# A change to a kernel

A Trainium2 kernel in raw Bass. Each change is traced through the code before it is run; then its result is given, and at the end why.

## The inputs

From the reference program:

~~~python
D_MODEL = 1024
BATCH = 1
SEQ = 512
DEPTH = 1
EPS = 1e-6
D_FF = 2816
FFN_RES_WEIGHT = 0.5
CONV_DIM = D_MODEL
CONV_K = 3
GLA_HEADS = 4
GLA_DK = D_MODEL // 2 // GLA_HEADS
GLA_DV = D_MODEL // GLA_HEADS
GLA_QK = GLA_HEADS * GLA_DK
GLA_V = GLA_HEADS * GLA_DV
GATE_RANK = 16
GATE_TAU = 16.0
CHUNK = 64
IN_SIZES = (CONV_DIM, CONV_DIM, CONV_DIM, GLA_QK, GLA_QK, GLA_V, GATE_RANK, GLA_V, D_MODEL, D_MODEL)
IN_COLS = sum(IN_SIZES)
SPLIT_POINTS = tuple(int(s) for s in np.cumsum(IN_SIZES)[:-1])
GRID_W = 64
NA_HEADS = 8
NA_HEAD_DIM = 64
NA_WIDTH = NA_HEADS * NA_HEAD_DIM
NA_ROWS = 8
NA_COLS = 16
RET_HEADS = 4
RET_QK_DIM = 64
RET_V_DIM = 2 * RET_QK_DIM
RET_QK_WIDTH = RET_HEADS * RET_QK_DIM
RET_V_WIDTH = RET_HEADS * RET_V_DIM
RET_CHUNK = 128
ROPE_BASE = 10000.0
MIX_WIDTH = NA_WIDTH + RET_V_WIDTH
IN_WIDTH = 3 * NA_WIDTH + 2 * RET_QK_WIDTH + 2 * RET_V_WIDTH
D_FF_2 = 4 * D_MODEL
NEG = -1e30
F32 = jnp.float32
_drawn_inputs = setup_inputs
def setup_inputs(seed=0):
    out = dict(first_inputs(seed))
    for name, value in second_inputs(seed + 1).items():
        if name != "x":
            out[name + "_2"] = value
    return out
def setup_inputs(seed=0):
    import zlib
    import numpy as np
    out = dict(_drawn_inputs(seed))
    spreads = {}
    factors = {'norm_ffn1_g': 3.689,
     'gate_b': 3.791,
     'gla_norm_g': 8.0,
     'norm_ffn2_g': 6.05,
     'na_rpb_2': 127.178,
     'ret_norm_gain_2': 18.836,
     'norm_mix_2': 3.119,
     'norm_mlp_2': 9.711,
     'norm_final_2': 19.085}
    for name, (base, spread) in spreads.items():
        noise = np.random.default_rng([zlib.crc32(name.encode()), seed]).standard_normal(out[name].shape)
        drawn = base * np.exp(spread * noise) if base else spread * noise
        out[name] = __import__('jax').numpy.asarray(drawn.astype(out[name].dtype))
    for name, factor in factors.items():
        out[name] = (out[name] * factor).astype(out[name].dtype)
    return out
~~~

## The kernel

This version passes the check below. Parts that the changes do not touch are left out, as marked.

~~~python
from contextlib import ExitStack
import numpy as np
import concourse.bass as bass
from concourse import mybir
ALU = mybir.AluOpType
ACT = mybir.ActivationFunctionType
AX_X = mybir.AxisListType.X
F32 = mybir.dt.float32
F32R = mybir.dt.float32r
I32 = mybir.dt.int32
P = 128
T = 512
D = 1024
KT = D // P
# ... lines 15 to 17 left out
KB = 1024
# ... lines 19 to 32 left out
FG = [(0, 8), (8, 16), (16, 22)]
# ... lines 34 to 42 left out
    def add(self, ins):
        ins.then_inc(self.sem, 1)
        self.n += 1
    def wait(self):
        self.eng.wait_ge(self.sem, self.n)
JS = (7, 5)
# ... lines 49 to 55 stand in the diff
U0 = {}
BANK = []
FREE = []
EV0 = []
EVN = []
PAIR = {}
# ... lines 62 to 72 left out
def _units():
    plan = []
    def add(name, n, k0, k1, banks, pair=False):
        if pair:
            PAIR[len(plan)] = len(PAIR)
        plan.append((name, n, k0, k1, banks))
    def ffn(name, gu, dn, js):
        U0[name] = len(plan)
# ... lines 81 to 86 left out
    def rows(name, count, banks, *inputs):
        U0[name] = len(plan)
        for i in range(count):
            for w in inputs:
                add(w, i, 0, 8, banks)
    def two(name, i):
# ... lines 93 to 95 left out
        U0[name] = len(plan)
        for half in range(halves):
# ... lines 98 to 103 left out
    rows("conv", 8, 3, "w_cc", "w_cu", "w_cb")
    U0["ga"] = len(plan)
    for i in range(0, 8, 2):
        two("w_ga", i)
        add("w_oc", i, 0, 8, 7)
        add("w_oc", i + 1, 0, 8, 7)
    U0["gates"] = len(plan)
# ... lines 111 to 117 stand in the diff
    rows("rot", 2, 2, "w_rq", "w_rk")
    rows("nqk", 4, 2, "w_nq", "w_nk")
    rows("rg", 4, 2, "w_rg")
    rows("out2", 8, 7, "w_out2")
    U0["mlp"] = len(plan)
# ... lines 123 to 153 left out
    for u, (name, n, k0, k1, banks) in enumerate(plan):
# ... lines 155 to 232 left out
NU = len(_plan)
_at, _freed = _counts(_plan)
END = [(_at + i) % 7 for i in range(7)]
# ... lines 236 to 242 stand in the diff
DFIRST = [p for p in DPAIRS if p - 2 not in DPAIRS]
def group_of(p):
    return max(i for i, d in enumerate(DFIRST) if d <= p)
def blocks(u):
    name, n, k0, k1 = UNITS[u]
# ... lines 248 to 263 left out
def build(nc, dr, out):
    at = [int(nc.sbuf_base)]
    def sb(name, shape, dt=F32, off=None):
        nb = 4 * int(np.prod(shape[1:]))
        if off is None:
            off = (at[0] + 31) // 32 * 32
            at[0] = off + nb
        t = nc.alloc_sbuf_tensor_at(name, list(shape), dt, offset=off)
        return t, off
    X, _ = sb("X", [P, KT, T])
    Hhi, oHhi = sb("Hhi", [P, KT, T], F32R)
    Hlo, oHlo = sb("Hlo", [P, KT, T], F32R)
    EBD, _ = sb("EBD", [P, 4, 4, 8])
    Ahi, oAhi = sb("Ahi", [P, KT, T], F32R)
    Alo, oAlo = sb("Alo", [P, KT, T], F32R)
    RAWS, _ = sb("raw", [P, NRAW, 1024])
    WHS, _ = sb("wh", [P, NW, 1024], F32R)
    WLS, _ = sb("wl", [P, NW, 1024], F32R)
# ... lines 282 to 285 left out
    R, _ = sb("R", [P, T])
    SUM1, _ = sb("SUM1", [P, 3, T])
    SUM3, _ = sb("SUM3", [P, 3, T])
    SS, SS2 = SUM1[:, 0, :], SUM1[:, 2, :]
    TMS, _ = sb("tm", [P, NTMP, T + 8])
    TM = [TMS[:, i, :] for i in range(NTMP)]
    TMF = TMS[:, :, :].rearrange("p i n -> p (i n)")
    at[0] += 32
    vec, _ = sb("vec", [P, NVEC])
    gfm, _ = sb("gfm", [P, 8])
    ident, _ = sb("ident", [P, P])
    ones, _ = sb("ones", [P, P])
    st, _ = sb("st", [P, 8, 16])
    rt, _ = sb("rt", [P, 16])
    rt2, _ = sb("rt2", [P, 16])
    small, _ = sb("small", [P, 108])
    M = (at[0] + 31) // 32 * 32 + 128
    VT, _ = sb("VT", [P, 4, D], off=M)
    MC, _ = sb("MC", [P, KT, T], off=M)
    QR, _ = sb("QR", [P, 4, T], off=M + 16 * KB)
    KR, _ = sb("KR", [P, 4, T], off=M + 24 * KB)
    O, _ = sb("O", [P, KT, T], off=M + 16 * KB)
    MGhi, _ = sb("MGhi", [P, KT, T], F32R, off=M + 32 * KB + 64)
    QI, _ = sb("QI", [P, 4, T], off=M + 32 * KB)
    KS, _ = sb("KS", [P, 4, T], off=M + 40 * KB)
    MGlo, _ = sb("MGlo", [P, KT, T], F32R, off=M + 48 * KB + 64)
    MBF, _ = sb("MBF", [P, 8, 256], off=M)
    MThi, _ = sb("MThi", [P, 4, 4, 256], F32R, off=M + 32 * KB)
    MTlo, _ = sb("MTlo", [P, 4, 4, 256], F32R, off=M + 48 * KB)
    KST, _ = sb("KST", [P, T], off=M + 48 * KB)
    ST, _ = sb("ST", [P, T], off=M + 50 * KB)
    STATE, _ = sb("STATE", [P, 4, 256], off=M + 52 * KB)
    QO, _ = sb("QO", [P, 2, 256], off=M + 56 * KB)
    KE, _ = sb("KE", [P, 2, 256], off=M + 58 * KB)
    SCM, _ = sb("SCM", [P, T], off=M + 60 * KB)
    CAU, _ = sb("CAU", [P, T], off=M + 62 * KB)
    OT, _ = sb("OT", [P, 4, D], off=M)
    NQ, _ = sb("NQ", [P, 4, T], off=M)
    NK, _ = sb("NK", [P, 4, T], off=M + 8 * KB)
    VB, _ = sb("VB", [P, 8, T], off=M + 16 * KB)
    RB = [sb(f"RB{i}", [P, 2, BW], off=M + 32 * KB + 2304 * i)[0] for i in range(2)]
    NAM, _ = sb("NAM", [P, 3, 32], off=M + 37 * KB)
    RQ, _ = sb("RQ", [P, 2, T], off=M + 38 * KB)
    RK, _ = sb("RK", [P, 2, T], off=M + 42 * KB)
    RV, _ = sb("RV", [P, 4, T], off=M + 46 * KB)
    NV, _ = sb("NV", [P, 4, T], off=oAhi + 8 * KB)
    ROPE, _ = sb("ROPE", [P, 2, T], off=oAlo + 8 * KB)
    GD, _ = sb("GD", [P, GW], off=oAlo + 12 * KB)
    DG, _ = sb("DG", [P, 4, P], off=M + 54 * KB)
    KFB, _ = sb("KFB", [P, 2, 4, P], off=M + 56 * KB)
    RS, _ = sb("RS", [P, T], off=M + 62 * KB)
# ... lines 337 to 340 left out
    RS2, _ = sb("RS2", [P, T], off=oAlo)
    RS3, _ = sb("RS3", [P, T], off=oAlo + 2 * KB)
    PT2, _ = sb("PT2", [P, T], off=oAhi + 6 * KB)
    XF, _ = sb("XF", [P, P], off=oAlo + 15 * KB)
    XB, _ = sb("XB", [P, P], off=oAlo + 15 * KB + 512)
    YH, _ = sb("YH", [P, 4, T], off=oAhi + 8 * KB)
    BThi, _ = sb("BThi", [P, NP, 4, 256], F32R, off=M)
    BTlo, _ = sb("BTlo", [P, NP, 4, 256], F32R, off=M + 28 * KB)
# ... lines 349 to 354 stand in the diff
    BK = [PS[:, i, :] for i in range(8)]
    TA = [t[:, 0:T] for t in TM] + [SUM3[:, 0, :]]
    RT = [SS, SS2, RS[:, :]]
    G = [RQ[:, 0, :], RQ[:, 1, :], RK[:, 0, :], RK[:, 1, :]]
    RET_S = [SS2, SS, RS2[:, :], RS3[:, :]]
# ... lines 360 to 364 left out
    def f32(ap):
        return ap.bitcast(F32)
    def vc(name, i=0, n=1):
        return vec[:, VECO[name] + i:VECO[name] + i + n]
# ... lines 369 to 380 left out
    def src(u):
        name, n, k0, k1 = UNITS[u]
# ... lines 383 to 393 left out
    LEFT, RIGHT = slice(0, 256), slice(256, 512)
    def layer(u):
        return (u >= U0["glr"]) + (u >= U0["ffn2"]) + (u >= U0["mlp"])
    def sums_of(p):
        odd = PAIR[p] % 2
# ... lines 399 to 425 left out
    def sp_program(sp):
        for n in range(KT):
            sp.dma_start(X[:, n, :], dr["xt"][n]).then_inc(s[f"x{n}"], 16)
# ... lines 429 to 461 left out
    def pool_program(pool):
# ... lines 463 to 495 left out
        for t in range(4):
            pool.tensor_tensor(four(RV[:, t, :]), four(RV[:, t, :]),
                               small[:, 24 + 4 * t:28 + 4 * t].unsqueeze(2).broadcast_to([P, 4, P]),
                               ALU.subtract).then_inc(s["rvc"], 1)
# ... lines 500 to 520 left out
    def act_program(act):
        own = Own(act, s["ao"])
        def hi(u):
            if u >= NU or u == U0["glr"]:
                return
            n = 128 * blocks(u)
            act.wait_ge(s[f"raw{RSL[u]}"], RN[u])
            if WF[u] > 0:
                act.wait_ge(s["pe"], WF[u])
            act.activation(WH[WS[u]][:, 0:n], RAW[RSL[u]][:, 0:n], ACT.Copy).then_inc(s["wh"], 1)
        def pair_hi(p, k):
# ... lines 532 to 538 left out
            act.activation(split(WHF, p, k), part(p, k), ACT.Copy).then_inc(s["wh"], 1)
        def feed(u):
            if u in PAIR:
                pair_hi(u, 0)
            elif u - 1 in PAIR:
                pair_hi(u - 1, 1)
                pair_hi(u - 1, 2)
            else:
                hi(u)
        def tap(p, i):
# ... lines 549 to 552 left out
            act.activation(dst, BK[BANK[p][b]][:, LEFT], ACT.Copy).then_inc(s["tp"], 1)
        def pair_next(u, c):
            if u in PAIR:
# ... lines 556 to 565 stand in the diff
            if n > 2:
# ... lines 567 to 572 stand in the diff
            tap(p, 0)
            pair_hi(p, 4)
            tap(p, 1)
# ... lines 576 to 584 stand in the diff
            else:
                hi(v)
                hi(v + 1)
        def operands(i, kp):
            act.wait_ge(s["bf"], 4 * i + kp + 1)
            dst, blk = (MThi[:, :, kp, :], MBF[:, 0:4, :]) if i == 1 else (BThi[:, :, kp, :], BF[:, 0:NP, :])
            act.activation(dst, blk, ACT.Copy).then_inc(s["bh"], 1)
        def to_h(n, g):
            act.activation(Hhi[:, n, :], X[:, n, :], ACT.Copy, scale=g).then_inc(s["hh"], 1)
        def square(n):
            act.activation(SS if n == 0 else TA[n % 2], X[:, n, :], ACT.Square).then_inc(s["sq"], 1)
        def sums_hi(src, dst):
            act.activation(dst[:, 7, :], src, ACT.Copy).then_inc(s["sh"], 1)
        def rows(c, m, y, t):
            act.wait_ge(s["nm"], c)
            own.add(act.activation(y, m, ACT.Ln))
            own.wait()
            own.add(act.activation(y, y, ACT.Exp, scale=-0.5))
            own.wait()
            act.activation(t, y, ACT.Square).then_inc(s["na"], 1)
# ... lines 605 to 610 left out
        def ffn(f, after):
            def silu(u, j):
                act.wait_ge(s["ev"], EVN[u])
                act.activation(TA[2 + j % 2], TA[j % 2], ACT.Silu).then_inc(s["silu"], 1)
            def pair_a(j, k):
                act.wait_ge(s["ev"], EV0[GU[f, g] + 2 * k] + 4)
                act.activation(Ahi[:, k, :], TA[4 + k % 2], ACT.Copy).then_inc(s["ah"], 1)
            for g, (a, b) in enumerate(FG):
                for j in range(a, min(b, JS[f])):
                    u = GU[f, g] + 2 * (j - a)
                    kp = j - JS[f] + 5
                    if f == 0 and j == 0:
                        hi(3)
                        hi(4)
                        hi(5)
                        norm(1)
# ... lines 627 to 633 stand in the diff
                    if f == 0 and j < 3:
                        hi(6 + j)
                    elif j == JS[f] - 1:
# ... lines 637 to 643 left out
                    act.wait_ge(s["ev"], EVN[u + 1])
                    act.activation(Ahi[:, j - a, :], TA[6 + j % 2], ACT.Copy).then_inc(s["ah"], 1)
# ... lines 646 to 650 left out
                for j in range(first, b):
# ... lines 652 to 665 left out
                        pair_hi(v, 1)
                        pair_hi(v, 2)
                    else:
# ... lines 669 to 675 stand in the diff
                for n in range(KT):
                    u = DN[f, g] + n
                    if u in PAIR:
                        down_pair(u)
                    if u in PAIR or u - 1 in PAIR:
# ... lines 681 to 687 stand in the diff
        def after1(n):
            to_h(n, vc("gm", n))
            square(n)
        def after2(n):
# ... lines 692 to 695 left out
            act.activation(SS2 if n == 0 else TA[2 + n % 2], X[:, n, :], ACT.Square,
                           scale=vc("gf", n)).then_inc(s["sq"], 1)
# ... lines 698 to 705 left out
        def gla_mid(n):
# ... lines 707 to 719 left out
            elif 0 <= (n - 5) // 2 < 4:
                h = (n - 5) // 2
                act.wait_ge(s["od"], 2 * h + 1)
                act.activation(TA[5], O[:, osl(2 * h), :], ACT.Square).then_inc(s["osq"], 1)
                act.wait_ge(s["od"], 2 * h + 2)
                act.activation(TA[6], O[:, osl(2 * h + 1), :], ACT.Square).then_inc(s["osq"], 1)
                act.wait_ge(s["oss"], h + 1)
                sums_hi(TA[5], Hhi)
        def gla_end(n):
            if n % 2 == 0 and 0 <= (n - 2) // 2 < 4:
                h = (n - 2) // 2
                act.wait_ge(s["ktr"], h + 1)
                act.activation(KST[:, 0:3 * P], BK[3 if h % 2 == 0 else 5][:, 0:3 * P], ACT.Copy).then_inc(s["kstc"], 1)
        act.dma_start(RAWS[:, 0:2, 0:256], dr["w_first"][0]).then_inc(s["fd0"], 16)
        act.preload_act_table_set(LN_SET)
        for n in range(KT):
# ... lines 736 to 739 left out
            if n % 2 == 1 and n < 7:
# ... lines 741 to 743 left out
                act.activation(WHS[:, 0:2, c], RAWS[:, 0:2, c], ACT.Copy).then_inc(s["fh"], 1)
        hi(2)
        for n in range(KT):
            if n > 2:
                act.wait_ge(s["ss"], n - 2)
# ... lines 749 to 754 left out
        for i in range(8):
# ... lines 756 to 759 left out
            if i % 4 == 3:
                half = i // 4
# ... lines 762 to 776 left out
        for n in range(32):
# ... lines 778 to 782 left out
            if n >= 8:
                i, j = divmod(n - 8, 3)
                if j == 1:
                    act.wait_ge(s["ev"], EVN[u])
                    act.activation(TA[3], TM[2][:, 0:T], ACT.Copy, scale=vc("cw0", i)).then_inc(s["cvy"], 1)
                if j == 2 and i < 7:
                    act.wait_ge(s["ev"], EVN[u])
                    act.activation(Hhi[:, i, :], TA[1], ACT.Copy).then_inc(s["ah"], 1)
# ... lines 791 to 797 left out
        def second_left(p, func, second):
            act.wait_ge(s["pe"], PEN[p][6])
            act.activation(second[:, LEFT], BK[BANK[p][0]][:, LEFT], func, scale=-1.0).then_inc(s["tz"], 1)
# ... lines 801 to 804 left out
        for i in range(0, 8, 2):
# ... lines 806 to 810 left out
            if i == 0:
                act.wait_ge(s["ev"], EVN[p - 1])
                act.activation(Hhi[:, 7, :], TA[1], ACT.Copy).then_inc(s["ah"], 1)
# ... lines 814 to 821 left out
        for k, (name, i) in enumerate(GATES):
# ... lines 823 to 832 left out
            def gated_hi(r):
                act.wait_ge(s["rgm"], r + 1)
                act.activation(Hhi[:, r, :], TA[5 + r % 2 * 2], ACT.Copy).then_inc(s["ah"], 1)
# ... lines 836 to 851 left out
            elif i > 0:
                act.wait_ge(s["rgm"], i)
            first_row(p, func, first, second)
        second_left(p, func, second)
        for i in range(8):
# ... lines 857 to 868 stand in the diff
        act.dma_start(ROPE[:, :, :], dr["rope"]).then_inc(s["rope"], 16)
        act.dma_start(NAM[:, :, :], dr["nam"]).then_inc(s["nam"], 16)
        for i in range(4):
            u = U0["nv"] + i
            hi(u + 2)
# ... lines 874 to 876 left out
            if i == 3:
                act.wait_ge(s["rt"], 2)
                for t in range(4):
# ... lines 880 to 883 left out
                    act.activation(NV[:, t, :], BK[3 + t][:, :], ACT.Copy, scale=rt[:, t:t + 1]).then_inc(s["nvt"], 1)
        act.preload_act_table_set(LN_SET)
        act.activation(L1, vc("dec", 0, 16), ACT.Exp).then_inc(s["lga"], 1)
# ... lines 887 to 917 left out
        def ret_kv(h):
            kv = four(BK[RB_KV[h]][:, :])
            act.wait_ge(s["rkv"], (1, 2, 4, 3)[h])
            act.activation(SFB[h][0:64, 1, :], kv[0:64, 0, :], ACT.Copy).then_inc(s["rkc"], 1)
            act.activation(SFB[h][64:P, 2, :], kv[64:P, 3, :], ACT.Copy).then_inc(s["rkc"], 1)
        def ret_o(h):
# ... lines 924 to 927 left out
            act.activation(YH[:, h, :], BK[RB_O[h]][:, :], ACT.Copy).then_inc(s["roa"], 1)
            act.activation(RT[RT_Q[h]], BK[RB_O[h]][:, :], ACT.Square).then_inc(s["roa"], 1)
# ... lines 930 to 937 left out
        def na_t(p):
            act.wait_ge(s["nat"], p + 1)
            act.activation(PT[p % 3], BK[5][:, :], ACT.Copy).then_inc(s["ntc"], 1)
# ... lines 941 to 1121 left out
    def dve_program(dve):
        own = Own(dve, s["vo"])
        def lo(u):
            if u >= NU:
                return
            if u == U0["glr"]:
                dve.wait_ge(s[f"raw{RSL[u]}"], RN[u])
                for i, done in enumerate(("wh", "wl")):
                    w, g = (t[:, 128 * i:128 * i + 128].rearrange("p (k n) -> p k n", k=4) for t in (RAW[RSL[u]], KST))
                    dve.tensor_tensor(g, w, vc("gm", 4 * i, 4).unsqueeze(2).broadcast_to([P, 4, 32]),
                                      ALU.mult).then_inc(s[done], 1)
                return
            n = 128 * blocks(u)
            dve.wait_ge(s["wh"], WN[u])
            dve.tensor_tensor(WL[WS[u]][:, 0:n], RAW[RSL[u]][:, 0:n], f32(WH[WS[u]][:, 0:n]),
                              ALU.subtract).then_inc(s["wl"], 1)
        def pair_lo(p, k):
            dve.wait_ge(s["wh"], WN[p][k])
            dve.tensor_tensor(split(WLF, p, k), part(p, k), f32(split(WHF, p, k)), ALU.subtract).then_inc(s["wl"], 1)
# ... lines 1141 to 1155 left out
        def feed(u):
            if u in PAIR:
                total(u, 2)
                pair_lo(u, 0)
            elif u - 1 in PAIR:
                pair_lo(u - 1, 1)
                total(u - 1, 4)
                pair_lo(u - 1, 2)
            else:
                lo(u)
        def normed(i, kp):
# ... lines 1167 to 1169 left out
            elif i > 0:
                dve.wait_ge(s["wl"], WN[max(p for p in PAIR if layer(p) < i)][3])
# ... lines 1172 to 1176 left out
        def sums_of_blocks(i, kp):
            if i == 1:
                t1, t2, t3, t4, b11, b12, b21, b22 = (MBF[:, c, :] for c in range(8))
            else:
                b11, t1, t2, b21, t3, b22, t4, b12 = (BF[:, c, :] for c in range(8))
# ... lines 1182 to 1187 left out
            dve.scalar_tensor_tensor(out=t4, in0=t2, scalar=-1.0, in1=b21, op0=ALU.mult,
                                     op1=ALU.subtract).then_inc(s["bf"], 1)
        def low_blocks(i, kp):
            dve.wait_ge(s["bh"], 4 * i + kp + 1)
            if i == 1:
                dve.tensor_tensor(MTlo[:, :, kp, :], MBF[:, 0:4, :], f32(MThi[:, :, kp, :]),
                                  ALU.subtract).then_inc(s["bl"], 1)
            else:
                dve.tensor_tensor(BTlo[:, :, kp, :], BF[:, 0:NP, :], f32(BThi[:, :, kp, :]),
                                  ALU.subtract).then_inc(s["bl"], 1)
        def build(step):
# ... lines 1199 to 1201 left out
            elif what == "sums":
                sums_of_blocks(3, kp)
            else:
                low_blocks(3, kp)
        def merge(p, i, dst):
            b, c, t, kept = ((2, 3, 1, TA[0][:, LEFT]), (0, 4, 2, TA[0][:, RIGHT]), (1, 5, 3, TA[1][:, LEFT]))[i]
# ... lines 1208 to 1224 stand in the diff
            own.add(dve.tensor_tensor(left[:, 0, :], first_of(g, 2 * kp)[:, LEFT], right, ALU.subtract))
            last = dve.tensor_tensor(left[:, 1, :], middle, right, ALU.subtract)
            if kp == 3:
                last.then_inc(s["tf"], 1)
            else:
                own.add(last)
        def squares_middle(g, kp):
            t1, t2, t4 = (TF[:, kp, i, :] for i in (0, 3, 1))
            own.wait()
            own.add(dve.scalar_tensor_tensor(out=t2, in0=t1, scalar=-1.0, in1=t2, op0=ALU.mult, op1=ALU.subtract))
            own.wait()
            last = dve.scalar_tensor_tensor(out=t4, in0=t2, scalar=-1.0, in1=t4, op0=ALU.mult, op1=ALU.subtract)
            if kp == 3:
                last.then_inc(s["tf"], 1)
            else:
# ... lines 1240 to 1251 stand in the diff
            dve.wait_ge(s["pe"], PEN[p][6])
            dve.scalar_tensor_tensor(out=X[:, n, LEFT], in0=BK[BANK[p][0]][:, LEFT], scalar=-scale,
                                     in1=X[:, n, LEFT], op0=ALU.mult, op1=ALU.add).then_inc(s["ev"], 1)
        def closed(n):
            dve.wait_ge(s["sq"], 48 + n + 1)
# ... lines 1257 to 1262 stand in the diff
            if p not in DFIRST:
                down_last(p - 2, scale)
            pair_lo(p, 3)
            if lows and p in DFIRST:
                lows(2)
            pair_lo(p, 4)
            if v in PAIR:
                total(v, 2)
                pair_lo(v, 0)
            dve.wait_ge(s["ev"], EV0[p])
            merge(p, 0, TA[2][:, LEFT])
            if lows and p in DFIRST:
                lows(3)
            merge(p, 1, TA[1][:, RIGHT])
            dve.wait_ge(s["ev"], EV0[p] + 2)
            own.add(dve.scalar_tensor_tensor(out=X[:, n + 1, RIGHT], in0=TA[1][:, RIGHT], scalar=-scale,
# ... lines 1279 to 1284 stand in the diff
            else:
                lo(v)
            merge(p, 2, TA[2][:, RIGHT])
            dve.wait_ge(s["ev"], EV0[p] + 3)
            own.add(dve.scalar_tensor_tensor(out=X[:, n, :], in0=TA[2], scalar=scale, in1=X[:, n, :],
                                             op0=ALU.mult, op1=ALU.add))
            if v in PAIR:
                pair_lo(v, 2)
            else:
# ... lines 1294 to 1299 stand in the diff
            dve.wait_ge(s["hh"], base + n + 1)
            dve.scalar_tensor_tensor(out=Hlo[:, n, :], in0=X[:, n, :], scalar=g, in1=f32(Hhi[:, n, :]),
                                     op0=ALU.mult, op1=ALU.subtract).then_inc(s["hl"], 1)
        def add_square(n, sq, ss):
            dve.wait_ge(s["sq"], sq + n + 1)
            if n > 0:
                dve.wait_ge(s["ss"], ss + n - 1)
                dve.tensor_tensor(SS, SS, TA[n % 2], ALU.add).then_inc(s["ss"], 1)
        def sums_lo(n, src, hi, lo):
            dve.wait_ge(s["sh"], n)
            dve.tensor_tensor(lo[:, 7, :], src, f32(hi[:, 7, :]), ALU.subtract).then_inc(s["sl"], 1)
# ... lines 1311 to 1318 left out
        def norm(c, r, u=None):
# ... lines 1320 to 1322 left out
            newton(c, TA[6], TA[7], TA[8])(R[:, :]).then_inc(s["r"], 1)
            dve.wait_ge(s["r"], r)
        def root(c, dst, src):
            m, sq, y, t = (st[:, i, 0:4] for i in range(4))
# ... lines 1327 to 1335 left out
        def spread(r):
            dve.wait_ge(s["rrow"], r // 2)
            dve.tensor_copy(R[:, :], BK[7][:, :]).then_inc(s["r"], 1)
            dve.wait_ge(s["r"], r)
        def times_r(u, dst):
            dve.wait_ge(s["pe"], PEN[u])
            dve.tensor_tensor(dst, BK[BANK[u]][:, :], R[:, :], ALU.mult).then_inc(s["ev"], 1)
        def add_x(u, n):
            dve.wait_ge(s["pe"], PEN[u])
            dve.tensor_tensor(X[:, n, :], BK[BANK[u]][:, :], X[:, n, :], ALU.add).then_inc(s["ev"], 1)
        def h_lo(base, j, src):
            dve.wait_ge(s["ah"], base + j + 1)
            dve.tensor_tensor(Hlo[:, j, :], src, f32(Hhi[:, j, :]), ALU.subtract).then_inc(s["al"], 1)
        def a_lo(base, j, src):
            dve.wait_ge(s["ah"], base + j + 1)
            dve.tensor_tensor(Alo[:, j, :], src, f32(Ahi[:, j, :]), ALU.subtract).then_inc(s["al"], 1)
        def ffn(f, after, sums):
            def product(p, j):
# ... lines 1354 to 1360 left out
                dve.scalar_tensor_tensor(out=dst[:, LEFT], in0=BK[BANK[p][0]][:, LEFT], scalar=-1.0,
                                         in1=TA[3][:, LEFT], op0=ALU.mult, op1=ALU.mult).then_inc(s["ev"], 1)
            def turned(i):
                if i in (2, 4, 6):
                    turned_ends(i // 2 - 1)
# ... lines 1366 to 1372 stand in the diff
                    kp = j - JS[f] + 5
                    if f == 0 and j == 0:
                        lo(3)
                        lo(4)
# ... lines 1377 to 1383 stand in the diff
                        low_blocks(2 * f, kp - 1)
                    elif kp == 0:
                        normed(2 * f, kp)
                    dve.wait_ge(s["silu"], f * FT + j + 1)
                    own.add(dve.tensor_tensor(TA[4 + j % 2], TA[2 + j % 2], R[:, :], ALU.mult))
# ... lines 1389 to 1411 left out
                    dve.wait_ge(s["ev"], EVN[u + 1])
# ... lines 1413 to 1441 left out
                for n in range(KT):
# ... lines 1443 to 1448 left out
                        a_lo(38 * f + a, b - 1 - a, TA[4 + (b - 1) % 2])
                    feed(u + 2)
                    if g == 1 and n == 0:
# ... lines 1452 to 1458 stand in the diff
                    if g == 2:
                        if n > 0:
                            sums(n - 1)
                        dve.wait_ge(s["ev"], EVN[u])
                        after(n)
            sums(KT - 1)
# ... lines 1465 to 1470 left out
        def sums2(n):
            dve.wait_ge(s["sq"], 24 + 2 * n + 2)
            if n > 0:
                dve.wait_ge(s["ss"], 21 + 2 * n - 2)
                dve.tensor_tensor(SS, SS, TA[n % 2], ALU.add).then_inc(s["ss"], 1)
                dve.tensor_tensor(SS2, SS2, TA[2 + n % 2], ALU.add).then_inc(s["ss"], 1)
        def gate(h):
            z, e1, m = TA[h % 2], TA[2 + h % 2], TA[4 + h % 2]
            dve.wait_ge(s["gp"], h + 1)
            dve.tensor_scalar(z, BK[7][:, :], vc("gb", h), None, ALU.add).then_inc(s["gz"], 1)
# ... lines 1481 to 1484 left out
        def decays(h):
            b3 = chunks(KS[:, h, :])
            own.wait()
            dve.tensor_tensor(chunks(TA[0]), b3, b3[:, :, 31:32].broadcast_to([P, 8, C64]),
                              ALU.subtract).then_inc(s["dd"], 1)
            dve.tensor_tensor(chunks(TA[3]), b3[:, :, 63:64].broadcast_to([P, 8, C64]), b3,
                              ALU.subtract).then_inc(s["dd"], 1)
# ... lines 1492 to 1495 left out
        def evac_q(u, h):
# ... lines 1497 to 1501 left out
            dve.wait_ge(s["ev"], EVN[u])
# ... lines 1503 to 1505 left out
            dve.tensor_tensor(chunks(QI[:, h, :]), chunks(QR[:, h, :]),
                              EBD[:, h, 2, :].unsqueeze(2).broadcast_to([P, 8, C64]), ALU.mult).then_inc(s["qd"], 1)
        def evac_k(u, h):
# ... lines 1509 to 1515 left out
            dve.wait_ge(s["ev"], EVN[u])
# ... lines 1517 to 1568 left out
                dve.tensor_copy(TA[0], ps).then_inc(s["ev"], 1)
# ... lines 1570 to 1575 left out
                dve.tensor_tensor(u2[:, 2:T + 2], ps, TA[0], ALU.mult).then_inc(s["ev"], 1)
# ... lines 1577 to 1585 left out
                dve.tensor_tensor(TA[1], ps, TA[3], ALU.mult).then_inc(s["ev"], 1)
# ... lines 1587 to 1617 left out
                dve.tensor_tensor(KR[:, 3, :], BK[BANK[u]][:, :], R[:, :], ALU.mult).then_inc(s["ev"], 1)
# ... lines 1619 to 1669 left out
                dve.tensor_tensor(MC[:, i + r, :], BK[BANK[u]][:, :], TA[3 + r], ALU.mult).then_inc(s["ev"], 1)
# ... lines 1671 to 1714 left out
        for i in range(8):
            u = U0["og"] + i
            lo(u + 2)
            dve.wait_ge(s["pe"], PEN[u])
            dve.tensor_tensor(TA[i % 2], BK[BANK[u]][:, :], O[:, osl(i), :], ALU.mult).then_inc(s["ev"], 1)
            dve.wait_ge(s["ev"], EVN[u])
# ... lines 1721 to 1732 stand in the diff
            lo(U0["nv"] + i + 2)
            if i == 1:
                r1, r2, q, m = (rt2[:, 4 * c:4 * c + 4] for c in range(4))
# ... lines 1736 to 2047 left out
    def pe_program(pe):
        def unit(u, hi, lo, ready="", base=0, mid=None):
            halves = u + 1 in PAIR and layer(u) != 1
            nb = blocks(u)
            ps, wh, wl = BK[BANK[u]][:, :], WH[WS[u]], WL[WS[u]]
            pe.wait_ge(s["wl"], WN[u])
            if FREE[u] is not None:
                pe.wait_ge(s[FREE[u][0]], FREE[u][1])
            for k in range(nb):
                c = slice(column(u, k) * P, column(u, k) * P + P)
                if k == nb // 2 and mid:
                    mid()
                if ready and base + k >= 0:
                    pe.wait_ge(s[ready], base + k + 1)
                if halves and k == nb - 1:
                    for t in (LEFT, RIGHT):
                        pe.matmul(ps[:, t], wh[:, c], hi[:, k, t], start=False, stop=False)
                        pe.matmul(ps[:, t], wh[:, c], lo[:, k, t], start=False, stop=False)
                        last = pe.matmul(ps[:, t], wl[:, c], hi[:, k, t], start=False, stop=(t == RIGHT))
                    continue
                pe.matmul(ps, wh[:, c], hi[:, k, :], start=(k == 0), stop=False)
                pe.matmul(ps, wh[:, c], lo[:, k, :], start=False, stop=False)
                last = pe.matmul(ps, wl[:, c], hi[:, k, :], start=False, stop=(k == nb - 1))
            last.then_inc(s["pe"], 1)
        def wide(name, half, free, steps, between=None):
# ... lines 2073 to 2094 left out
        def split_sum(hi, lo):
            one = ones[:, :].bitcast(F32R)
            pe.matmul(BK[7][:, :], one, hi, start=True, stop=False)
            pe.matmul(BK[7][:, :], one, lo, start=False, stop=True).then_inc(s["nsum"], 1)
# ... lines 2099 to 2117 left out
                    if k == 7:
                        last.then_inc(s["pe"], 1)
        def block(p, c, kp):
# ... lines 2121 to 2128 stand in the diff
            if c in (0, 3, 5):
                k, half = {0: (kp, LEFT), 3: (kp + 4, LEFT), 5: (kp + 4, RIGHT)}[c]
                return Ahi[:, k, half], Alo[:, k, half]
            i = (1, 2, 4, 6).index(c)
            return MThi[:, i, kp, :], MTlo[:, i, kp, :]
        def pair(p):
            first = PREVP[p] is None or layer(PREVP[p]) < layer(p)
            for c, b in enumerate((0, 1, 0, 2, 0, 1, 0)):
                pe.wait_ge(s["wl"], WN[p][STEP[c]])
                if c in (0, 1, 3):
                    pe.wait_ge(s[FREE[p][b][0]], FREE[p][b][1])
                elif c in (2, 4):
                    pe.wait_ge(s["tp"], 3 * PAIR[p] + c - 1)
                elif c == 6:
                    pe.wait_ge(s["ev"], EV0[p] + 2)
                ps = BK[BANK[p][b]][:, LEFT]
                whi, wlo = WHP[WS[p][c]], WLP[WS[p][c]]
                new = c in (0, 1, 3)
                for kp in range(4):
                    w = slice(kp * P, kp * P + P)
                    bhi, blo = block(p, c, kp)
                    if first and c == 0:
                        pe.wait_ge(s["bl"], 4 * layer(p) + kp + 1)
                    if p in DFIRST and c == 1 and layer(p) < 3:
                        pe.wait_ge(s["tl"], 4 * group_of(p) + kp + 1)
                    elif p in DFIRST and c in (1, 2, 4, 6) and kp == 0 and layer(p) == 3:
                        pe.wait_ge(s["tl"], 4 * group_of(p) + (1, 2, 4, 6).index(c) + 1)
                    pe.matmul(ps, whi[:, w], bhi, start=(new and kp == 0), stop=False, skip_group_check=not new)
                    pe.matmul(ps, whi[:, w], blo, start=False, stop=False, skip_group_check=not new)
                    last = pe.matmul(ps, wlo[:, w], bhi, start=False, stop=(kp == 3),
                                     skip_group_check=not new)
                last.then_inc(s["pe"], 1)
        def ffn(f, ready):
            for g, (a, b) in enumerate(FG):
                for j in range(a, b):
# ... lines 2164 to 2168 left out
                    elif f == 0 and j == 1:
                        unit(u, Hhi, Hlo)
                        pe.wait_ge(s["ss"], 7)
# ... lines 2172 to 2322 left out
        for i in range(0, 8, 2):
# ... lines 2324 to 2327 left out
            else:
                unit(u + 2, Hhi, Hlo)
            unit(u + 3, Hhi, Hlo)
        for i in range(8):
            pair(U0["gates"] + 2 * i)
        unit(U0["og"], Hhi, Hlo, "al", 30)
# ... lines 2334 to 2341 stand in the diff
        def ret_k(hp):
            if hp == 0:
                pe.wait_ge(s["rot"], 2)
# ... lines 2345 to 2390 left out
        def na_s(p):
            hp = p // 4
            k3 = NK[:, hp, :].rearrange("p (r c) -> p r c", c=64)
            pe.wait_ge(s["ev"], EVN[U0["nqk"] + 2 * hp + 1])
# ... lines 2395 to 2529 left out
        pe.wait_ge(s["ex"], KT)
# ... lines 2531 to 2545 left out
        pe.wait_ge(s["ex"], KT + 1)
# ... lines 2547 to 2569 left out
def _tiles(w):
    k, n = w.shape
    return np.ascontiguousarray(w.reshape(k // P, P, n // P, P).transpose(2, 1, 0, 3))
def _mixed(t, groups):
    for k in groups:
        t[:, :, k:k + 8] = t[:, :, [k, k + 2, k + 4, k + 6, k + 1, k + 3, k + 5, k + 7]]
    return t
# ... lines 2577 to 2581 left out
def _layout(a):
# ... lines 2583 to 2587 left out
    m["w_d1"] = _mixed(_tiles(a["ffn1_w_down"][0]), [FG[1][0]])
    m["w_gu2"] = _tiles(a["ffn2_w_gu"][0])
    m["w_d2"] = _mixed(_tiles(a["ffn2_w_down"][0]), [FG[1][0]])
# ... lines 2591 to 2594 left out
    for name, n in sizes:
        part = w[:, o:o + n]
        o += n
        if name == "glr":
            part = np.concatenate([part, np.zeros((D, 32 - n), f)], axis=1)
            m["w_glr"] = np.ascontiguousarray(part.reshape(1, KT, P, 32).transpose(0, 2, 1, 3))
        else:
# ... lines 2602 to 2608 stand in the diff
        part = w[:, o:o + n]
        o += n
        m["w_" + name] = _wide(part) if name in ("nv", "rv") else _tiles(part)
    m["w_out2"] = _tiles(a["w_out_2"][0])
    m["w_up"] = _tiles(a["w_up_2"][0])
    m["w_dn"] = _mixed(_tiles(a["w_down_2"][0]), [8 * g for g in MIXED])
# ... lines 2615 to 2634 left out
def _constants():
# ... lines 2636 to 2644 left out
    for p, cb in enumerate((0, 1, 3)):
        col = 16 * cb + qj
        key = [0, 8, 24, 32][cb] + kj
        lo = np.clip(col - 8, 0, 48)
# ... lines 2649 to 2670 left out
~~~

## The check

Each version is built for the chip and then run in the instruction-level simulator with its race detector on. The run must end, and the outputs must be finite and agree with the reference within bounds. A version can fail by a data race, a semaphore race, a deadlock, NaN or inf, wrong values, a read of memory that it has not written, or a refusal by the build. The simulator fills memory that was never written with NaN and refuses most reads of bytes that still belong to an earlier tile. The race detector takes semaphore waits and drains, with what follows from them, as order. Queue order serves between TensorE's matmuls and transposes, except in the row-tile case below; on another engine it does not order a compute instruction's write after an earlier compute instruction's read, whatever the distance. It also counts as data races, when nothing orders them, two engines on one PSUM bank and 32-partition quadrant, reads included; two matmuls from different row tiles of one tiling mode into one bank and quadrant; and two Pool instructions in which different Q7 cores both read or both write the same 16 partitions, the cores being counted from each operand's start partition. A wait on an engine's compute instruction covers its earlier compute instructions. Most reads of SBUF or PSUM bytes last written under another tensor's name are refused, padding included.

## Change 1, to the kernel above

~~~diff
--- before.py
+++ after.py
@@ -49,7 +49,7 @@
 NP = 7
 STEP = (0, 1, 1, 2, 3, 3, 4)
 NS = 5
-DOWN = ("w_d1", "w_d2", "w_dn")
+DOWN = ("w_d1", "w_d2", "w_dn", "w_o")
 MIXED = (1, 2, 3)
 GATES = [(name, i) for half in (0, 4) for name in ("w_r", "w_gb") for i in (half, half + 2)]
 UNITS = []
@@ -111,7 +111,9 @@
     for name, i in GATES:
         two(name, i)
     rows("og", 8, 7, "w_og")
-    rows("o", 8, 7, "w_o")
+    U0["o"] = len(plan)
+    for n in range(KT):
+        add("w_o", n, 0, 8, 7, n in (2, 4, 6))
     ffn("ffn2", "w_gu2", "w_d2", JS[1])
     wide("nv", "w_nv", 1)
     wide("rv", "w_rv", 1)
@@ -236,7 +238,9 @@
 END_FREE = [FREE[NU - 1] if i == 0 else _freed[b] for i, b in enumerate(END)]
 def interleaved(u):
     name, n, k0, k1 = UNITS[u]
-    return name in DOWN and k1 - k0 == 8 and (k0 // 8 in MIXED if name == "w_dn" else k0 == FG[1][0])
+    if name in ("w_d1", "w_d2"):
+        return k0 == FG[1][0]
+    return name == "w_o" or name == "w_dn" and k0 // 8 in MIXED
 def column(u, k):
     return k // 2 + k % 2 * 4 if interleaved(u) else k
 DPAIRS = [p for p in sorted(PAIR) if UNITS[p][0] in DOWN]
@@ -349,6 +353,9 @@
     BF, _ = sb("BF", [P, NP + 1, 256], off=M + 56 * KB)
     THhi, _ = sb("THhi", [P, 4, 4, 256], F32R, off=oHhi + 448)
     THlo, _ = sb("THlo", [P, 4, 4, 256], F32R, off=oHlo + 448)
+    OThi, _ = sb("OThi", [P, 4, 4, 256], F32R, off=oAhi - 64)
+    OTlo, _ = sb("OTlo", [P, 4, 4, 256], F32R, off=oAlo - 64)
+    OTF, _ = sb("OTF", [P, 4, 4, 256], off=oAlo - 64)
     TF, _ = sb("TF", [P, 4, 4, 256], off=oHlo + 448)
     assert M + 64 * KB <= 229376 and M % 512 == 64, M
     PS = nc.alloc_psum_tensor("ps", [P, 8, 512], F32)
@@ -556,10 +563,11 @@
                 pair_hi(u, c)
         def turned_hi(i, kp):
             act.wait_ge(s["tf"], 4 * i + kp + 1)
-            act.activation(THhi[:, kp, :, :], TF[:, kp, :, :], ACT.Copy).then_inc(s["th"], 1)
+            hi, full = (OThi, OTF) if i == 1 else (THhi, TF)
+            act.activation(hi[:, kp, :, :], full[:, kp, :, :], ACT.Copy).then_inc(s["th"], 1)
         def squares_hi(g, c):
             i = (0, 3, 2, 1)[c]
-            act.wait_ge(s["tf"], 6 + 2 * g + 1 + (c % 2))
+            act.wait_ge(s["tf"], 10 + 2 * g + 1 + (c % 2))
             act.activation(THhi[:, :, i, :], TF[:, :, i, :], ACT.Copy).then_inc(s["th"], 1)
         def closing(n):
             act.wait_ge(s["ev"], EVN[MLP_DN[3] + n])
@@ -567,6 +575,12 @@
                 act.wait_ge(s["ss"], 42 + n - 2)
             act.activation(R[:, :] if n == 0 else TA[6 + n % 2], X[:, n, :], ACT.Square).then_inc(s["sq"], 1)
             act.activation(X[:, n, :], X[:, n, :], ACT.Copy, scale=vc("gf2", n)).then_inc(s["ex"], 1)
+        def normed_row(n):
+            act.wait_ge(s["ev"], EVN[U0["o"] + n])
+            to_h(n, vc("g2", n))
+            if n > 2:
+                act.wait_ge(s["ss"], 14 + n - 2)
+            act.activation(R[:, :] if n == 0 else TA[6 + n % 2], X[:, n, :], ACT.Square).then_inc(s["sq"], 1)
         def down_pair(p, g=0):
             v, n = p + 2, UNITS[p][1]
             pair_hi(p, 3)
@@ -576,9 +590,13 @@
             pair_next(v, 0)
             if g == 3:
                 closing(n - 2)
+            if layer(p) == 1:
+                normed_row(n - 2)
             tap(p, 2)
             if g == 3:
                 closing(n - 1)
+            if layer(p) == 1:
+                normed_row(n - 1)
             if v in PAIR:
                 pair_hi(v, 1)
                 pair_hi(v, 2)
@@ -627,7 +645,7 @@
                     elif j == 0:
                         hi(u + 2)
                         act.wait_ge(s["ss"], 21)
-                        sums_hi(SS, Ahi)
+                        sums_hi(R[:, :], Ahi)
                         hi(u + 3)
                         norm(6)
                     silu(u, j)
@@ -669,7 +687,7 @@
                         hi(v)
                         hi(v + 1)
                     if g == 1 and j - a in (4, 6):
-                        turned_hi(f, (j - a) // 2 - 2)
+                        turned_hi(2 * f, (j - a) // 2 - 2)
                     act.wait_ge(s["ev"], EV0[p] + 3)
                     act.activation(TA[3], TA[2], ACT.Silu).then_inc(s["silu"], 1)
                 pair_a(b - 1, b - 1 - a)
@@ -681,7 +699,7 @@
                         continue
                     feed(u + 2)
                     if g == 1:
-                        turned_hi(f, 2 + n)
+                        turned_hi(2 * f, 2 + n)
                     if g == 2:
                         act.wait_ge(s["ev"], EVN[u])
                         after(n)
@@ -857,12 +875,18 @@
             hi(U0["og"] + i + 2)
             act.wait_ge(s["mgm"], i + 1)
             act.activation(MGhi[:, i, :], TA[2 + i % 2], ACT.Copy).then_inc(s["mgh"], 1)
+            if i in (2, 4, 6):
+                turned_hi(1, i // 2 - 1)
         for n in range(KT):
             u = U0["o"] + n
-            hi(u + 2)
-            act.wait_ge(s["ev"], EVN[u])
-            to_h(n, vc("g2", n))
-            square(n)
+            if u in PAIR:
+                down_pair(u)
+            elif u - 1 not in PAIR:
+                if n == 0:
+                    turned_hi(1, 3)
+                feed(u + 2)
+        normed_row(6)
+        normed_row(7)
         ffn(1, after2)
         act.wait_ge(s["pe"], PEN[LAST2])
         act.dma_start(GD[:, :], dr["gd"]).then_inc(s["gd"], 16)
@@ -1208,17 +1232,17 @@
             dve.wait_ge(s["pe"], PEN[p][c])
             dve.wait_ge(s["tp"], 3 * PAIR[p] + t)
             dve.tensor_tensor(dst, BK[BANK[p][b]][:, LEFT], kept, ALU.add).then_inc(s["ev"], 1)
-        def turned_ends(kp):
-            e = TA[4][:, RIGHT].unsqueeze(1).broadcast_to([P, 2, 256])
-            two = TMF[:, 4 * (T + 8):4 * (T + 8) + 2 * (T + 264)].rearrange("p (i n) -> p i n", i=2)[:, :, LEFT]
-            own.add(dve.tensor_tensor(TF[:, kp, 0:4:2, :], two, e, ALU.subtract))
-        def turned_middle(kp):
-            t1, t2, t4 = (TF[:, kp, i, :] for i in (0, 3, 1))
-            own.wait()
-            own.add(dve.scalar_tensor_tensor(out=t2, in0=t1, scalar=-1.0, in1=TA[5][:, RIGHT], op0=ALU.mult,
+        def turned_ends(kp, full=TF, i=4):
+            e = TA[i][:, RIGHT].unsqueeze(1).broadcast_to([P, 2, 256])
+            two = TMF[:, i * (T + 8):i * (T + 8) + 2 * (T + 264)].rearrange("p (i n) -> p i n", i=2)[:, :, LEFT]
+            own.add(dve.tensor_tensor(full[:, kp, 0:4:2, :], two, e, ALU.subtract))
+        def turned_middle(kp, full=TF, odd=5):
+            t1, t2, t4 = (full[:, kp, i, :] for i in (0, 3, 1))
+            own.wait()
+            own.add(dve.scalar_tensor_tensor(out=t2, in0=t1, scalar=-1.0, in1=TA[odd][:, RIGHT], op0=ALU.mult,
                                              op1=ALU.subtract))
             own.wait()
-            dve.scalar_tensor_tensor(out=t4, in0=t2, scalar=-1.0, in1=TA[5][:, LEFT], op0=ALU.mult,
+            dve.scalar_tensor_tensor(out=t4, in0=t2, scalar=-1.0, in1=TA[odd][:, LEFT], op0=ALU.mult,
                                      op1=ALU.subtract).then_inc(s["tf"], 1)
         def squares_ends(g, kp):
             left, middle, right = TF[:, kp, 0:4:2, :], TF[:, kp, 3, :], first_of(g, 2 * kp)[:, RIGHT]
@@ -1240,12 +1264,13 @@
                 own.add(last)
         def squares_lo(g, c):
             i = (0, 3, 2, 1)[c]
-            dve.wait_ge(s["th"], 4 * (1 + g) + c + 1)
+            dve.wait_ge(s["th"], 4 * (2 + g) + c + 1)
             dve.tensor_tensor(THlo[:, :, i, :], TF[:, :, i, :], f32(THhi[:, :, i, :]),
                               ALU.subtract).then_inc(s["tl"], 1)
         def turned_lo(i, kp):
             dve.wait_ge(s["th"], 4 * i + kp + 1)
-            dve.tensor_tensor(THlo[:, kp, :, :], TF[:, kp, :, :], f32(THhi[:, kp, :, :]),
+            lo, hi, full = (OTlo, OThi, OTF) if i == 1 else (THlo, THhi, TF)
+            dve.tensor_tensor(lo[:, kp, :, :], full[:, kp, :, :], f32(hi[:, kp, :, :]),
                               ALU.subtract).then_inc(s["tl"], 1)
         def down_last(p, scale):
             n = UNITS[p][1] + 1
@@ -1257,6 +1282,12 @@
             if n > 0:
                 if n > 1:
                     dve.wait_ge(s["ss"], 42 + n - 1)
+                dve.tensor_tensor(R[:, :], R[:, :], TA[6 + n % 2], ALU.add).then_inc(s["ss"], 1)
+        def normed_row(n):
+            to_h(16, n, vc("g2", n))
+            dve.wait_ge(s["sq"], 16 + n + 1)
+            if n > 0:
+                dve.wait_ge(s["ss"], 14 + n - 1)
                 dve.tensor_tensor(R[:, :], R[:, :], TA[6 + n % 2], ALU.add).then_inc(s["ss"], 1)
         def down_pair(p, scale, lows=None, g=0):
             n, v = UNITS[p][1], p + 2
@@ -1279,6 +1310,8 @@
                                              in1=X[:, n + 1, RIGHT], op0=ALU.mult, op1=ALU.add))
             if g == 3:
                 closed(n - 2)
+            if layer(p) == 1:
+                normed_row(n - 2)
             if v in PAIR:
                 pair_lo(v, 1)
                 total(v, 4)
@@ -1294,6 +1327,8 @@
                 lo(v + 1)
             if g == 3:
                 closed(n - 1)
+            if layer(p) == 1:
+                normed_row(n - 1)
             if v not in DPAIRS:
                 down_last(p, scale)
         def to_h(base, n, g):
@@ -1366,7 +1401,7 @@
                 if i in (3, 5, 7):
                     turned_middle(i // 2 - 1)
                 if i in (5, 7):
-                    turned_lo(f, i // 2 - 2)
+                    turned_lo(2 * f, i // 2 - 2)
             for g, (a, b) in enumerate(FG):
                 for j in range(a, min(b, JS[f])):
                     u = GU[f, g] + 2 * (j - a)
@@ -1377,7 +1412,7 @@
                         norm(1, 1, 5)
                     elif j == 0:
                         lo(u + 2)
-                        sums_lo(5, SS, Ahi, Alo)
+                        sums_lo(5, R[:, :], Ahi, Alo)
                         norm(6, 3, u + 3)
                     times_r(u, TA[j % 2])
                     if kp > 0:
@@ -1452,7 +1487,7 @@
                         turned_ends(3)
                         turned_middle(3)
                     if g == 1:
-                        turned_lo(f, 2 + n)
+                        turned_lo(2 * f, 2 + n)
                     dve.wait_ge(s["pe"], PEN[u])
                     dve.scalar_tensor_tensor(out=X[:, n, :], in0=BK[BANK[u]][:, :], scalar=0.5, in1=X[:, n, :],
                                              op0=ALU.mult, op1=ALU.add).then_inc(s["ev"], 1)
@@ -1721,12 +1756,22 @@
             dve.tensor_tensor(TA[2 + i % 2], TA[i % 2], MC[:, i, :], ALU.add).then_inc(s["mgm"], 1)
             dve.wait_ge(s["mgh"], i + 1)
             dve.tensor_tensor(MGlo[:, i, :], TA[2 + i % 2], f32(MGhi[:, i, :]), ALU.subtract).then_inc(s["mgl"], 1)
+            if i % 2 == 1:
+                turned_ends(i // 2, OTF, 2)
+                turned_middle(i // 2, OTF, 3)
+            if i in (3, 5, 7):
+                turned_lo(1, i // 2 - 1)
         for n in range(KT):
             u = U0["o"] + n
-            lo(u + 2)
-            add_x(u, n)
-            to_h(16, n, vc("g2", n))
-            add_square(n, 16, 14)
+            if u in PAIR:
+                down_pair(u, 1.0)
+            elif u - 1 not in PAIR:
+                feed(u + 2)
+                if n == 0:
+                    turned_lo(1, 3)
+                add_x(u, n)
+        normed_row(6)
+        normed_row(7)
         dve.tensor_tensor(gfm[:, :], vc("gf", 0, 8), vc("gm2", 0, 8), ALU.mult).then_inc(s["gfx"], 1)
         ffn(1, after2, sums2)
         for i in range(4):
@@ -2121,8 +2166,12 @@
             if p in DPAIRS:
                 if c in (0, 3, 5):
                     k, half = {0: (2 * kp, LEFT), 3: (2 * kp + 1, LEFT), 5: (2 * kp + 1, RIGHT)}[c]
+                    if layer(p) == 1:
+                        return MGhi[:, k, half], MGlo[:, k, half]
                     return Ahi[:, k, half], Alo[:, k, half]
                 i = (1, 6, 4, 2).index(c)
+                if layer(p) == 1:
+                    return OThi[:, kp, i, :], OTlo[:, kp, i, :]
                 return THhi[:, kp, i, :], THlo[:, kp, i, :]
             if layer(p) != 1:
                 return BThi[:, c, kp, :], BTlo[:, c, kp, :]
@@ -2334,8 +2383,9 @@
         for i in range(1, 8):
             unit(U0["og"] + i, Hhi, Hlo)
         unit(U0["o"], MGhi, MGlo, "mgl", 0)
-        for n in range(1, KT):
-            unit(U0["o"] + n, MGhi, MGlo)
+        unit(U0["o"] + 1, MGhi, MGlo)
+        for n in (2, 4, 6):
+            pair(U0["o"] + n)
         ffn(1, "hl")
         wide("nv", 0, nv_free, nv_steps)
         wide("rv", 0, rv_free, rv_steps)
@@ -2602,7 +2652,7 @@
             m["w_" + name] = _wide(part) if name == "v" else _tiles(part)
     m["w_oc"] = _tiles(a["w_out_conv"][0])
     m["w_og"] = _tiles(a["w_out_gla"][0])
-    m["w_o"] = _tiles(a["w_o"][0])
+    m["w_o"] = _mixed(_tiles(a["w_o"][0]), [0])
     w = a["w_in_2"][0]
     o = 0
     for name, n in [("nq", 512), ("nk", 512), ("nv", 512), ("rq", 256), ("rk", 256), ("rv", 512), ("rg", 512)]:
~~~

### Trace

**Step 1. Hunks, in order.**
- `DOWN` gains `"w_o"`. The plan for `o` keeps 8 units of 8 blocks, with pairs at n = 2, 4, 6.
- `interleaved` now accepts `w_o`.
- `OThi` is placed at `oAhi - 64`; `OTlo` and `OTF` are placed at `oAlo - 64`, 16 KiB each.
- ACT: `turned_hi` selects buffers, `squares_hi` moves its base from 6 to 10, `normed_row` is new, `down_pair` calls it, `sums_hi` reads `R`, ffn indices become `2 * f`, and the og and o loops change.
- DVE: `turned_ends`/`turned_middle` take parameters, `squares_lo` moves to `2 + g`, `turned_lo` selects buffers, `normed_row` is new, and og and o change.
- PE: `block` gives layer 1 its own operands, and the o rows become 2 units and 3 pairs.
- Host: `w_o` is `_mixed` for group 0.

**Step 2. Weight order.** `_mixed` puts blocks [0,2,4,6,1,3,5,7] along the third axis of `_tiles`, which is k. Block 4 is therefore at position 2 and block 5 at position 6. `column` gives 4//2 + 0 = 2 and 5//2 + 4 = 6, so single rows 0 and 1 index correctly. The pairs take even blocks as one half and odd blocks as the other, and `block` uses `2 * kp` and `2 * kp + 1` of `MGhi`. These agree.

**Step 3. tf, th and tl counts.** Ffn1 gives tf 1..4, o gives 5..8, and ffn2 with `2 * f` = 2 gives 9..12. The MLP groups start at g = 1: `10 + 2 * g + 1` = 13, the first after 12. For th, `4 * (2 + g) + c + 1` = 13. On PE, `group_of` numbers d1 0, o 1, d2 2 and the MLP 3 onward, because `DFIRST` takes each pair whose p - 2 is not a down pair. Tl is awaited at 5..8, 9..12, then 13 onward. All three chains match.

**Step 4. Operands built in og.** At i = 1, TA[2] holds row 0 and TA[3] row 1. With i = 2 the view starts at 2·520 = 1040 with step 776; the second start is 1816 = 3·520 + 256, the right half of TA[3]. So slot 0 is TA2L − TA2R and slot 2 is TA3R − TA2R, the same algebra that i = 4 gave with TA[4] and TA[5]. DVE reads the tiles after `dve.wait_ge(s["mgh"], i + 1)`, and ACT's mgh follows mgm, so the DVE read after write is covered.

Is the next write of TA[2], at i = 2, ordered after these reads? Queue order would not do it. At i = 2 DVE first issues a multiply that increments ev and then waits `EVN[u]`. That wait covers the earlier instructions, including the last one of `turned_middle`, before mgm 3 writes TA[2]. TA[3] at i = 3 is covered likewise.

**Step 5. Turned handshakes.** ACT runs `turned_hi(1, 0)` at i = 2, kp 1 at i = 4, kp 2 at i = 6, and kp 3 at o n = 0. DVE produces kp 0 at i = 1, kp 1 at 3, kp 2 at 5, kp 3 at 7, and runs `turned_lo` at 3, 5, 7 and o n = 0. Each ACT wait needs an earlier DVE trip. At o n = 0 ACT does `turned_hi(1, 3)` then `feed`; DVE does `feed` then `turned_lo`. The feed wait on wh is met once ACT passes tf 8, which DVE has already given. No cycle appears.

**Step 6. Bytes under the new tensors.** `OThi` covers oAhi − 64 to oAhi + 16320. Its first 64 bytes are the tail of `EBD` (512 bytes). `OTF`/`OTlo` start where `OThi` ends, in the last 64 bytes of `Ahi`, so the two do not meet. `THlo` ends at oHlo + 16 KiB + 448, exactly where `OThi` begins. The printed EBD read is in `evac_q`, before the gates; others are left out. Gate pairs read `Ahi` and `Alo` on PE. DVE first writes `OTF` at og i = 1, after `PEN[og + 1]`, and matmuls complete in order per the Trainium skill's TensorE page, so those reads have finished. `OTlo` overwrites `OTF` only after th says ACT has read it, and nothing reads `OTF[kp]` afterwards.

**Step 7. PE pairs.** PE waited for every mgl row in unit o + 0, so c = 0 is covered. At c = 1 `tl` is awaited for each kp, 5..8; c = 2, 4 and 6 come later. `first` is false because the previous pair is a gate pair of layer 1, so no bl wait is wanted. DVE and ACT both feed o + 2 and o + 3 before entering the pair. `halves` stays false for o + 1 in layer 1, and the ordinary accumulation sequence starts at k = 0.

**Step 8. Rows and sums.** Pairs n = 2, 4, 6 give rows 0..5, and the tail calls give 6 and 7: each once. Row n needs its final left half; `down_last(p - 2)` runs at the next pair's start, and after n = 6 it runs because v is not in `DPAIRS`. ACT in pair 6 waits ev for row 4 before `tap(p, 2)`, already given by `down_last`; DVE's merge 2 comes after its row 4. No cycle there either.

Sq runs 17..24, and ss 15..21. ACT row 3 overwrites TA[7] after ss ≥ 15, which read row 1. Row 4 waits ss ≥ 16, row 2's read of TA[6]. Row 0 starts `R`; DVE reads it after sq 18. The sum at ss 21 feeds `sums_hi(R[:, :], Ahi)`, then `sums_lo`. Norm 6 rewrites `R` only after the PE sum, which needs both splits. TA[0] and TA[1] stay free for the taps.

**Step 9. Reuse after o.** `BF` and `BTlo` overlap `MGlo` and `MGhi`. DVE reaches `normed(2, 0)` after `down_last` has waited on the last `PEN[p][6]`, so PE has finished with them. `Ahi[:, 7, :]` is rewritten after ss 21, which also follows that wait. `Hhi` rows are written after ev of o rows, past all og matmuls. The -1.0 and 1.0 scalings give X + product.

**Step 10. What cannot be seen.** The bodies of `_counts`, `total`, the waits in `tap`, and the raw slot plan are left out. The printed lines key them on `PAIR`, which is updated, and the layout of two singles followed by three pairs matches the group 1 rows.

**Step 11. Weighing.** No printed line yields a fault. The riskiest access is the DVE write of `OTF` over `Alo`, closed by `dve.wait_ge(s["pe"], PEN[u])` in og; next is the TA[2]/TA[3] reuse, closed by the ev wait. The forecast is a pass, with the remaining risk in the left-out counting code and EBD readers.

Verdict before the run: it passes the check (chance of passing: 79 in 100).

### Result

The version passed the check. It also gave the right result on a Trainium2 chip.

## Why change 1 passed

A near version failed with a data race:

~~~text
RaceCondition: Single-core race (core 0)
READ(tm_61) without proper synchronization with prior op WRITE(tm_61) which is DVE instruction #816, but this READ is only synchronized with DVE instructions through #815.
Prior Instruction I-6379 : DVE TensorTensor wait:S[s_ev]>=183 out=[dt.float32@tm_61_set+1560:[[4160, 128], [1, 512]]] in=[dt.float32@tm_61_set+520:[[4160, 128], [1, 512]], dt.float32@MC_71_set+512:[[4096, 128], [1, 512]]] op=AluOpType.add  update:S[s_mgm]++1
[cut]
~~~

From that version to this one:

~~~diff
--- before.py
+++ after.py
@@ -1755,9 +1755,8 @@
             dve.wait_ge(s["ev"], EVN[u])
             dve.tensor_tensor(TA[2 + i % 2], TA[i % 2], MC[:, i, :], ALU.add).then_inc(s["mgm"], 1)
-            if i % 2 == 1:
-                turned_ends(i // 2, OTF, 2)
             dve.wait_ge(s["mgh"], i + 1)
             dve.tensor_tensor(MGlo[:, i, :], TA[2 + i % 2], f32(MGhi[:, i, :]), ALU.subtract).then_inc(s["mgl"], 1)
             if i % 2 == 1:
+                turned_ends(i // 2, OTF, 2)
                 turned_middle(i // 2, OTF, 3)
             if i in (3, 5, 7):
~~~

The easiest place to break was the new read of the mixed og rows. On an odd trip DVE writes `TA[3]` with the add that increments `mgm`. `turned_ends(i // 2, OTF, 2)` then reads both halves of `TA[2]` and the right half of `TA[3]`, also on DVE.

`dve.wait_ge(s["mgh"], i + 1)` stands between them. ACT increments `mgh` only after `act.wait_ge(s["mgm"], i + 1)`, so reaching that value proves the add complete.

The near version called `turned_ends` above that wait. Its message names the earlier write, I-6379: output offset 1560 = 3·520 is `TA[3]`, and the `MC` offset 512 makes it trip i = 1. The write is DVE #816, and the read is synchronized only through #815. The reading instruction is cut; it is likely the subtraction in `turned_ends`, the only instruction moved.

The deciding rule comes from the message, and the Trainium skill's VectorE page agrees: the DRAIN does not make a same-engine read after write safe, and a semaphore does. On a chip the near version is not run; the passing order gave the right result there.

The trace in hindsight. The forecast was right. Step 4 decided it: it placed the reads after the `mgh` wait, with 1040 + 776 = 1816 = 3·520 + 256 correct.

Step 8 is false in "Row n needs its final left half; `down_last(p - 2)` runs". `down_last` takes `UNITS[p][1] + 1`, so it finishes the left half of row n + 1 (row 5 for pair 4); row n is updated whole inside `down_pair`.

The other recounts hold: tf, th and tl at 13, sq 17..24, ss 15..21.

Step 10 rested on left-out lines, as did step 6 on `EBD` readers and step 8 on `EVN` for paired rows. The simulator's pass settles these for the check.

To carry over. To carry over: when a new VectorE instruction reads a tile that VectorE has just written, check that an explicit drain or a semaphore wait implying the write's completion stands before the read itself, not merely later in the same loop trip.
